# A change to a kernel

A Trainium2 kernel in raw Bass. Each change is traced through the code before it is run; then its result is given, and at the end why.

## The inputs

From the reference program:

~~~python
D_MODEL = 1024
BATCH = 1
SEQ = 256
DEPTH = 2
MEM_LEN = 256
HEAD_DIM = 64
LRU_WIDTH = 256
LRU_BLOCKS = 4
LRU_BLOCK = LRU_WIDTH // LRU_BLOCKS
CONV_WIDTH = 4
LRU_C = 8.0
FOX_HEADS = 8
FOX_WIDTH = FOX_HEADS * HEAD_DIM
RET_HEADS = 4
RET_WIDTH = RET_HEADS * HEAD_DIM
MIX_WIDTH = LRU_WIDTH + FOX_WIDTH + RET_WIDTH
SPLIT_SIZES = (LRU_WIDTH, LRU_WIDTH, FOX_WIDTH, FOX_WIDTH, FOX_WIDTH, FOX_HEADS, RET_WIDTH, RET_WIDTH, RET_WIDTH, RET_WIDTH)
IN_WIDTH = sum(SPLIT_SIZES)
CROSS_HEADS = 4
CROSS_HEAD_DIM = D_MODEL // CROSS_HEADS
D_FF = ((8 * D_MODEL + 3 * 256 - 1) // (3 * 256)) * 256
Q_BLOCK = 128
RET_CHUNK = 128
ROPE_THETA = 10000.0
EPS = 1e-6
NSA_HEADS = 8
NSA_KV_HEADS = 2
CMP_LEN = 32
CMP_STRIDE = 16
CMP_HIDDEN = 256
SLC_LEN = 64
SLC_TOPN = 16
NSA_WINDOW = 512
FORCE_SCORE = 1e4
SB_HEADS = 4
SWA_HEADS = 4
SWA_KV_HEADS = 2
SWA_WINDOW = 128
NUM_BUCKETS = 32
MAX_DISTANCE = 128
N_BIAS_HEADS = NSA_HEADS + SWA_HEADS
D_FF_2 = 2816
NORM_EPS = 1e-6
def setup_inputs(seed=0):
    out = dict(first_inputs(seed))
    for name, value in second_inputs(seed + 1).items():
        if name != "x":
            out[name + "_2"] = value
    return out
def setup_inputs(seed=0):
    import zlib
    import numpy as np
    out = dict(_drawn_inputs(seed))
    spreads = {}
    factors = {'post_mix_g': 2.709,
     'b_rg': 8.0,
     'b_ig': 8.0,
     'pre_cross_g': 3.152,
     'post_cross_g': 2.76,
     'pre_ffn_g': 2.673,
     'post_ffn_g': 3.909,
     'ffn1_norm_2': 8.0,
     'mix_norm_2': 8.0,
     'nsa_q_norm_2': 8.0,
     'nsa_k_norm_2': 8.0,
     'nsa_cmp_k_w1_2': 2.901,
     'nsa_cmp_k_w2_2': 2.865,
     'swa_q_norm_2': 8.0,
     'swa_k_norm_2': 8.0,
     'swa_sinks_2': 42.338,
     'ffn2_norm_2': 8.0}
    for name, (base, spread) in spreads.items():
        noise = np.random.default_rng([zlib.crc32(name.encode()), seed]).standard_normal(out[name].shape)
        drawn = base * np.exp(spread * noise) if base else spread * noise
        out[name] = __import__('jax').numpy.asarray(drawn.astype(out[name].dtype))
    for name, factor in factors.items():
        out[name] = (out[name] * factor).astype(out[name].dtype)
    return out
~~~

## The kernel

This version passes the check below. Parts that the changes do not touch are left out, as marked.

~~~python
from contextlib import ExitStack, contextmanager
import numpy as np
import concourse.bass as bass
from concourse import mybir
F32 = mybir.dt.float32
F32R = mybir.dt.float32r
I32 = mybir.dt.int32
ACT = mybir.ActivationFunctionType
ALU = mybir.AluOpType
AX = mybir.AxisListType
P = 128
D = 1024
KT = D // P
S = 256
ST = S // P
DEPTH = 2
# ... lines 17 to 22 left out
COLS = 256
SLOT = KT * COLS
HK = KT // 2
RING = 4
N_CMP = (S - 32) // 16 + 1
N_CMP0 = (P - 32) // 16 + 1
VEC = 3 * P
# ... lines 30 to 35 stand in the diff
        out[name] = slice(at, at + w)
        at += w
    return out, at
SM1, SM1_W = columns(pre_mix=KT, post_mix=KT, pre_cross=KT, post_cross=KT, pre_ffn=KT, post_ffn=KT,
# ... lines 40 to 45 stand in the diff
class Counter:
    def __init__(self, loops, name, step=1):
        self.loops, self.name, self.step = loops, name, step
        self.sem = loops.nc.alloc_semaphore(name)
        self.done = 0
        loops.counters.append(self)
    def did(self, instruction):
        instruction.then_inc(self.sem, self.step)
        self.done += self.step
        return self.at(self.done)
    def at(self, value):
        return Mark(self, value, tuple(self.loops.open))
    def now(self):
        return self.at(self.done)
class Mark:
# ... lines 61 to 66 stand in the diff
            if per:
                out = loop.i * per + out
        return out
class Loop:
# ... lines 71 to 74 left out
    def adds(self, name):
        return self.known.get(name, 0)
    def keep(self, label, mark):
        self.found["keep " + label] = mark.value - self.start[mark.counter.name]
        self.kept[label] = mark.counter
    def last(self, label, counter):
        off = self.known.get("keep " + label, 0)
        return counter.at(self.start[counter.name] + off - self.adds(counter.name))
class Loops:
    def __init__(self, nc, known, final):
        self.nc, self.known, self.final = nc, known, final
        self.counters, self.open, self.engines, self.n = [], [], [], 0
    @contextmanager
    def run(self, rounds, engines=mybir.ALL_ENGINES):
# ... lines 89 to 92 left out
        for e in self.engines:
            e.passed.clear()
            e.settle()
        with self.nc.Fori(0, rounds, engines=engines) as i:
# ... lines 97 to 100 left out
        for e in self.engines:
            e.passed.clear()
        for c in self.counters:
            add = c.done - loop.start.get(c.name, 0)
            loop.found[c.name] = add
            c.done = loop.start.get(c.name, 0) + rounds * add
# ... lines 107 to 110 left out
class Engine:
    def __init__(self, loops, eng, name):
        self.eng, self.counter, self.passed = eng, Counter(loops, "steps_" + name), {}
        self.settled = loops.nc.alloc_semaphore("settled_" + name)
        loops.engines.append(self)
    def wait(self, *marks):
        for m in marks:
            if m is None:
                continue
            if isinstance(m, (list, tuple)):
                self.wait(*m)
                continue
            key = (m.counter.name, m.loops)
            if m.value <= self.passed.get(key, 0):
                continue
            self.passed[key] = m.value
            self.eng.wait_ge(m.counter.sem, m.number())
    def did(self, instruction):
        return self.counter.did(instruction)
    def settle(self):
        self.eng.sem_inc(self.settled)
    def now(self):
        return self.counter.now()
def build(nc, A, known, final):
    L = Loops(nc, known, final)
    pe, act, dve, pool = (Engine(L, e, n) for e, n in (
        (nc.tensor, "pe"), (nc.scalar, "act"), (nc.vector, "dve"), (nc.gpsimd, "pool")))
    T, AC, V, G = nc.tensor, nc.scalar, nc.vector, nc.gpsimd
    def sb(name, shape, dt=F32):
        return nc.alloc_sbuf_tensor(name, shape, dt)[tuple(slice(None) for _ in shape)]
    def sb_at(name, shape, dt, offset):
        return nc.alloc_sbuf_tensor_at(name, shape, dt, offset=offset)[tuple(slice(None) for _ in shape)]
    base = (nc.sbuf_base + 31) // 32 * 32
    shared = 13 * 2048 + 24 * 1024 + 16384
    nc.alloc_sbuf_tensor("shared", [P, shared // 4 + 16], F32)
    proj = sb_at("proj", [P, 13, 2, COLS], F32, base)
    gates = sb_at("gates", [P, 24, S], F32, base + 13 * 2048)
    hid_hi = sb_at("hid_hi", [P, FT, S], F32R, base)
    hid_lo = sb_at("hid_lo", [P, FT, S], F32R, base + FT * 1024)
    lru_at = [base + 13 * 2048 + n * 2048 for n in range(8)]
    xc, lru_r, lru_i, lru_a, lru_t, lru_u, lru_h, lru_g = (
        sb_at(f"lru{n}", [P, 2, S], F32, at) for n, at in enumerate(lru_at))
    mem_hi = sb_at("mem_hi", [P, KT, S], F32R, base + 13 * 2048 + 24 * 1024)
    mem_lo = sb_at("mem_lo", [P, KT, S], F32R, base + 13 * 2048 + 24 * 1024 + 8192)
    table = sb_at("table", [P, 12, S], F32, base + 13 * 2048 + 24 * 1024)
    raw = [sb(f"raw{r}", [P, HK, COLS]) for r in range(RING)]
    w_hi = [sb(f"w_hi{r}", [P, HK, COLS], F32R) for r in range(RING)]
    w_lo = [sb(f"w_lo{r}", [P, HK, COLS], F32R) for r in range(RING)]
    x = sb("x", [P, KT, S])
    xn = sb("xn", [P, KT, S])
    xn_hi, xn_lo = sb("xn_hi", [P, KT, S], F32R), sb("xn_lo", [P, KT, S], F32R)
    y_hi, y_lo = sb("y_hi", [P, KT, S], F32R), sb("y_lo", [P, KT, S], F32R)
    sq = sb("sq", [P, KT, S])
# ... lines 164 to 170 stand in the diff
    logit = [sb(f"logit{i}", [P, 2, 512]) for i in range(2)]
    probT = [sb(f"probT{i}", [P, 2, 512]) for i in range(2)]
    stat = sb("stat", [P, 8, 32])
    f8 = act_t[0:8]
    tbl34 = sb("tbl34", [34, 12])
    avg = sb("avg", [P, P])
    eps_t = sb("eps_t", [P, 2])
    kv_c = sb("kv_c", [P, 16 + 2 * HD])
    rows_8 = sb_at("rows_8", [8, 8 * P], F32, base + 45056)
    cos, sin = (sb_at(n, [P, S], F32, base + 45056 + 4096 + at) for n, at in (("cos", 0), ("sin", 1024)))
    onehot = sb_at("onehot", [34, VEC], F32, lru_at[3])
    c_late, c_early = xn, sq.rearrange("p a s -> p (a s)")[:, 0:8 * P].rearrange("p (h s) -> p h s", h=8)
    print("left", nc.sbuf_bytes_remaining)
    bank = [nc.alloc_psum_tensor(f"bank{i}", [P, 512], F32)[:, :] for i in range(8)]
    two = lambda b: b.rearrange("p (a s) -> p a s", a=2)
    dense = [two(bank[0]), two(bank[1])]
    acc = [two(bank[i]) for i in range(2, 6)]
    misc = [two(bank[6]), two(bank[7])]
    def c(name):
        return con[:, CON[name]]
    loaded = [Counter(L, f"loaded{r}", 16) for r in range(RING)]
    used = Counter(L, "halves_used")
    hi_done, lo_done = Counter(L, "halves_hi"), Counter(L, "halves_lo")
    stream = A["stream"]
    def load(n, r):
        nc.sync.dma_start(raw[r], stream[bass.ds(n, 1)].rearrange("o p (k c) -> (o p) k c", k=HK)
# ... lines 197 to 203 stand in the diff
    def split():
        for _ in range(2):
            m = hi_done.done
            r = m % RING
            loaded[r].done += 16
            free = used.at(m - RING + 1) if m >= RING else None
            act.wait(loaded[r].now(), free)
            hi = hi_done.did(AC.activation(w_hi[r], raw[r], ACT.Copy))
            dve.wait(hi, free)
            lo_done.did(V.tensor_tensor(w_lo[r], raw[r], w_hi[r].bitcast(F32), ALU.subtract))
    def halves(ahead=True):
        if hi_done.done == used.done:
            split()
        if ahead:
            split()
        for half in range(2):
            m = used.done
            pe.wait(lo_done.at(m + 1))
            yield half, m % RING
            assert used.done == m + 1
# ... lines 224 to 239 left out
    def slot_rows(out, hi, lo, ahead=True):
        for half, r in halves(ahead):
            for rt in range(ST):
                for k in range(HK):
                    m = products(out[:, rt, :], [t[:, half * HK + k, rt * P:(rt + 1) * P] for t in (hi, lo)],
                                 tile(r, k, slice(0, COLS)), half == 0 and k == 0 and rt == 0)
# ... lines 246 to 280 stand in the diff
    eps_set = pool.did(G.memset(eps_t[:, 1:2], 1.0))
    eps, one = eps_t[:, 0:1], eps_t[:, 1:2]
    scale_2 = scale.unsqueeze(1).broadcast_to([P, 2, S])
    def pair_of(b):
# ... lines 285 to 287 left out
    def sum_squares(src_of, after, adder):
        for b in range(4):
            act.wait(after[b])
            m = act.did(AC.activation(sq[:, pair_of(b), :], src_of(b), ACT.Square))
            if b:
                adder.wait(m)
                m = adder.did(adder.eng.tensor_tensor(sq[:, 0:2, :], sq[:, 0:2, :], sq[:, pair_of(b), :], ALU.add))
# ... lines 295 to 301 left out
    def inverse_root(src, w, ready, bias=eps):
        act.wait(ready)
        m = act.did(AC.activation(root_f[:, 0:w], src, ACT.Sqrt, bias=bias))
        dve.wait(m)
        return dve.did(V.reciprocal(rinv_f[:, 0:w], root_f[:, 0:w]))
    def norm_in(gain, hi, lo, update, free):
# ... lines 308 to 311 left out
        for b in range(5):
            if b < 4:
                updated.append(update(b))
                act.wait(updated[b])
                for k in (2 * b, 2 * b + 1):
                    m = act.did(AC.activation(hi[:, k, :], x[:, k, :], ACT.Copy, scale=gain[:, k:k + 1]))
# ... lines 318 to 342 left out
    def norm_add(gain, ready, scaled=False):
        load_sqrt()
        if scaled:
            m = dve.did(V.scalar_tensor_tensor(root[:, 1, :], root[:, 0, :], EPS, root[:, 0, :], ALU.mult, ALU.mult))
        ms = mean_square(sum_squares(lambda b: acc[b], ready, dve), misc[0][:, 0, :])
        if scaled:
            dve.wait(m, ms)
            m = dve.did(V.tensor_tensor(root[:, 1, :], misc[0][:, 0, :], root[:, 1, :], ALU.add))
            r = inverse_root(root[:, 1, :], S, m, 0.0)
        else:
            r = inverse_root(misc[0][:, 0, :], S, ms)
        def update(b):
            dve.wait(r)
            for k in (2 * b, 2 * b + 1):
                n = dve.did(V.scalar_tensor_tensor(sq[:, k, :], acc[b][:, k % 2, :], gain[:, k:k + 1],
                                                   rinv[:, 0, :], ALU.mult, ALU.mult))
            dve.wait(n)
            return dve.did(V.tensor_tensor(x[:, pair_of(b), :], x[:, pair_of(b), :], sq[:, pair_of(b), :], ALU.add))
        return update
# ... lines 362 to 366 left out
    def ffn(gain, update, last_ahead, free=None):
        before = [pe.now(), act.now(), dve.now()]
# ... lines 369 to 374 left out
        def silu(got):
            dve.wait(got, dve.now())
# ... lines 377 to 388 left out
        got = gate(fed)
        dve.wait(norm_scale(summed))
        read0, gated = silu(got)
        with L.run(FF // COLS - 1) as loop:
            pe.wait(loop.last("up read", dve.counter))
            up = slot_T(dense[1], xn_hi, xn_lo)
            loop.keep("up read", hidden(loop.i, up, loop.last("gated", act.counter)))
            pe.wait(loop.last("gate read", dve.counter))
# ... lines 397 to 399 left out
        pe.wait(dve.now(), act.now())
        hidden(FF // COLS - 1, slot_T(dense[1], xn_hi, xn_lo), act.now())
        pe.wait(dve.now(), act.now())
# ... lines 403 to 413 left out
        with L.run((n - 3) // 2) as loop:
# ... lines 415 to 417 left out
        if last_ahead:
            split()
        m = used.done
        pe.wait(lo_done.at(m + 2))
        complete = []
        for ct in range(KT):
            for k in range(2):
                mm = down_tile(n - 1, k, (m + k) % RING, ct)
                if ct == KT - 1:
                    used.did(mm)
            if ct % 2:
                complete.append(used.now() if ct == KT - 1 else pe.did(mm))
# ... lines 430 to 434 left out
    act.wait(mem_in, eps_set, con_in)
    dve.wait(con_in)
    pe.wait(avg_set)
    ms = mean_square(sum_squares(lambda b: xn[:, pair_of(b), :], [mem_in] * 4, dve), misc[0][:, 0, :])
    r = inverse_root(misc[0][:, 0, :], S, ms)
    dve.wait(r, mem_in)
    for b in range(4):
        for k in (2 * b, 2 * b + 1):
            n = dve.did(V.scalar_tensor_tensor(xn[:, k, :], xn[:, k, :], mem_g[:, k:k + 1], rinv[:, 0, :],
                                               ALU.mult, ALU.mult))
        act.wait(n)
        h = act.did(AC.activation(mem_hi[:, pair_of(b), :], xn[:, pair_of(b), :], ACT.Copy))
        dve.wait(h)
        mem_ready = dve.did(V.tensor_tensor(mem_lo[:, pair_of(b), :], xn[:, pair_of(b), :],
                                            mem_hi[:, pair_of(b), :].bitcast(F32), ALU.subtract))
    TWO_PI = 2 * np.pi
    C1 = 6.28125
# ... lines 452 to 458 stand in the diff
    p0 = dve.did(V.tensor_scalar(ang, posf, c("inv_freq"), None, ALU.mult))
    dve.wait(p0)
    for out, quarter in ((sin, 0.0), (cos, 0.25)):
        m = dve.did(V.tensor_scalar(turn, ang, 1.0 / TWO_PI, quarter, ALU.mult, ALU.add))
        for k in (MAGIC, -MAGIC):
            dve.wait(m)
            m = dve.did(V.tensor_scalar(turn, turn, k, None, ALU.add))
        dve.wait(m)
        m = dve.did(V.scalar_tensor_tensor(red, turn, -C1, ang, ALU.mult, ALU.add))
        for k in (C2, C3):
            dve.wait(m)
            m = dve.did(V.scalar_tensor_tensor(red, turn, -k, red, ALU.mult, ALU.add))
        dve.wait(m)
        m = dve.did(V.tensor_scalar(red, red, quarter * TWO_PI, float(np.float32(3.1415925)), ALU.add, ALU.min))
        dve.wait(m)
        m = dve.did(V.tensor_scalar(red, red, -float(np.float32(3.1415925)), None, ALU.max))
        act.wait(m)
        trig = act.did(AC.activation(out, red, ACT.Sin))
        dve.wait(trig)
    def tap(name, ap, ready):
        if name in A:
            pool.wait(ready)
            t = Counter(L, "tap_" + name, 16)
            m = t.did(G.dma_start(A[name], ap))
# ... lines 483 to 487 left out
    def out_rows(dst, r, got):
        act.wait(got)
        for rt in range(ST):
            m = act.did(AC.activation(dst[:, rt, :], dense[r][:, rt, :], ACT.Copy, scale=scale_col[:, rt:rt + 1]))
        return m
    def causal_values(out, v_of, pT, first=True, last=True):
        T.matmul(out, v_of(0), pT[:, 0:S], start=first, stop=False, skip_group_check=True)
        return T.matmul(out[:, P:S], v_of(1), pT[:, S:S + P], start=False, stop=last, skip_group_check=True)
    def slot_of(t, n):
# ... lines 497 to 511 stand in the diff
        dve.wait(norm_scale(summed, True))
        got.append(slot_T(dense[1], xn_hi, xn_lo))
        for r in range(2):
            out_T(proj[:, r, :, :], r, got[r])
        with L.run(3) as loop:
            for r in range(2):
                pe.wait(loop.last(f"out{r}", dve.counter))
                loop.keep(f"out{r}", out_T(slot_of(proj, loop.i * 2 + (2 + r)), r, slot_T(dense[r], xn_hi, xn_lo)))
        pe.wait(dve.now())
# ... lines 521 to 525 left out
        z = dve.did(V.tensor_tensor(f8[:, 0, :], dense[1][0:8, 0, :], scale[0:8, :], ALU.mult))
        act.wait(z)
        a = act.did(AC.activation(f8[:, 1, :], f8[:, 0, :], ACT.Abs, bias=small[0:8, SM1["fox_b"]]))
        dve.wait(z, a)
        z = dve.did(V.tensor_scalar(f8[:, 0, :], f8[:, 0, :], small[0:8, SM1["fox_b"]], 0.0, ALU.add, ALU.min))
        act.wait(a)
        a = act.did(AC.activation(f8[:, 1, :], f8[:, 1, :], ACT.Exp, scale=-1.0))
        act.wait(a)
        a = act.did(AC.activation(f8[:, 1, :], f8[:, 1, :], ACT.Ln, bias=one[0:8]))
# ... lines 535 to 537 left out
        m = dve.did(V.tensor_tensor_scan(f8[:, 1, :], ones_row, f8[:, 0, :], 0.0, ALU.mult, ALU.add))
# ... lines 539 to 548 left out
        for ct in range(2):
            w = lambda n: small[:, SM1["conv_w"].start + 2 * n + ct:SM1["conv_w"].start + 2 * n + ct + 1]
            m = dve.did(V.tensor_scalar(xc[:, ct, :], lx[:, ct, :], w(3), sm("conv_b")[:, ct:ct + 1], ALU.mult, ALU.add))
# ... lines 552 to 602 left out
        for h in range(8):
            pe.wait(read.get(h - 2))
            nsel = rows_8[:, h * P:(h + 1) * P]
            m = pe.did(T.matmul(acc[2 + h % 2][:, 0, :], nsel, f8[:, 1, :], start=True, stop=True))
            dve.wait(m)
            dve.did(V.tensor_tensor(c_late[:, h, :], acc[2 + h % 2][:, 0, :], c("causal"), ALU.add))
            read[h] = dve.did(V.tensor_tensor(c_early[:, h, :], acc[2 + h % 2][:, 0, 0:P],
                                              c("causal")[:, P:S], ALU.add))
        def fox_scores(h):
            q, k = proj[head_rows(h), h // 4, (h // 2) % 2, :], proj[head_rows(h), 2 + h // 4, (h // 2) % 2, :]
            out = acc[h % 2].rearrange("p a s -> p (a s)")
            pe.wait(scored.get(h - 2))
# ... lines 615 to 617 left out
        def fox_softmax(h, ready):
            src = acc[h % 2].rearrange("p a s -> p (a s)")
            lg = logit[h % 2][:, 0, :]
            s4 = stat[:, 0:4, 16 + 2 * (h % 2):18 + 2 * (h % 2)]
            dve.wait(ready, transposed.get(h - 2))
            dve.settle()
            dve.did(V.tensor_tensor_reduce(lg[:, 0:S], src[:, 0:S], c_late[:, h, :], 1.0, LOWEST, ALU.add, ALU.max, s4[:, 0, 0:1]))
            m = dve.did(V.tensor_tensor_reduce(lg[:, S:S + P], src[:, S:S + P], c_early[:, h, :], 1.0, LOWEST,
                                               ALU.add, ALU.max, s4[:, 0, 1:2]))
# ... lines 627 to 630 left out
            act.did(AC.activation(lg[:, 0:S], lg[:, 0:S], ACT.Exp, bias=s4[:, 1, 0:1], scale=0.125,
                                  accum_out=s4[:, 2, 0:1]))
            m = act.did(AC.activation(lg[:, S:S + P], lg[:, S:S + P], ACT.Exp, bias=s4[:, 1, 1:2], scale=0.125,
# ... lines 634 to 639 left out
        def causal_transpose(n, lg, dst_bank, dst, ready, free):
            pe.wait(ready, free)
            for to, frm in ((0, S), (1, 0), (2, P)):
                m = T.transpose(dst_bank[:, to * P:(to + 1) * P], lg[:, frm:frm + P], c("ident"))
            m = pe.did(m)
            transposed[n] = m
# ... lines 646 to 651 stand in the diff
                probs[n] = fox_softmax(n, s)
            if 1 <= n < 9:
                h = n - 1
                pTs[h] = causal_transpose(h, logit[h % 2][:, 0, :], bank[4 + h % 2], probT[h % 2][:, 0, :],
                                          probs[h], valued.get(h - 2))
            if n >= 2:
                h = n - 2
                o = misc[(h // 2) % 2][:, 0, :]
                pe.wait(pTs[h], ysplit.get(h // 2 - 2))
                v = lambda kt: proj[:, 10 + h // 4, kt, (h % 4) * HD:(h % 4 + 1) * HD]
                valued[h] = pe.did(causal_values(o[head_rows(h), :], v, probT[h % 2][:, 0, :]))
# ... lines 663 to 668 left out
        for n, src in enumerate((rq, rk)):
# ... lines 670 to 674 left out
            dve.wait(act.now())
            a1 = dve.did(V.tensor_tensor(dst, src, cos.unsqueeze(1).broadcast_to([P, 2, S]), ALU.mult))
            a2 = dve.did(V.tensor_tensor(other, misc[n], sin.unsqueeze(1).broadcast_to([P, 2, S]), ALU.mult))
            dve.wait(a2)
            rot_done.append(dve.did(V.tensor_tensor(dst, dst, other, ALU.add)))
        pe.wait(rot_done[1])
        read = {}
        for h in range(4):
            q, k = lru_a[head_rows(h), h // 2, :], lru_t[head_rows(h), h // 2, :]
            b = acc[h % 2].rearrange("p a s -> p (a s)")
            pe.wait(read.get(h - 2))
            T.matmul(b[:, 0:S], k[:, 0:P], q[:, :], start=True, stop=True)
            m = pe.did(T.matmul(b[:, S:S + P], k[:, P:S], q[:, P:S], start=True, stop=True))
            dve.wait(m, read.get(("v", h - 2)))
            dec = con[:, CON["decay"].start + h * S:CON["decay"].start + (h + 1) * S]
            dve.did(V.tensor_tensor(probT[h % 2][:, 0, 0:S], b[:, 0:S], dec, ALU.mult))
# ... lines 691 to 714 left out
        got = out_projection(y_hi, y_lo, ret_done, None)
        update = norm_add(sm("post_mix"), got)
        fed, summed = norm_in(sm("pre_cross"), xn_hi, xn_lo, update, None)
        for n in range(4):
            pe.wait(free.get(n))
# ... lines 720 to 725 left out
        for form, first in ((slot_T, 4), (slot_rows, 8)):
            with L.run(2) as loop:
                for r in range(2):
                    pe.wait(loop.last(f"out{r}", act.counter))
# ... lines 730 to 733 left out
            pe.wait(act.now())
        scored, transposed, valued, ysplit, probs, pTs = {}, {}, {}, {}, {}, {}
        for n in range(4 + 2):
            if n < 4:
                h = n
                pe.wait(scored.get(h - 2))
# ... lines 740 to 745 left out
                dve.wait(m, scored.get(h - 2))
# ... lines 747 to 749 left out
                act.wait(m, transposed.get(h - 2))
                for rt in range(2):
                    m = act.did(AC.activation(logit[h % 2][:, 0, rt * S:(rt + 1) * S], acc[h % 2][:, rt, :], ACT.Exp,
                                              bias=s4[:, 1, rt:rt + 1], scale=0.0625, accum_out=s4[:, 2, rt:rt + 1]))
# ... lines 754 to 757 left out
                for rt in range(2):
                    probs[h] = dve.did(V.tensor_scalar(logit[h % 2][:, 0, rt * S:(rt + 1) * S],
                                                       logit[h % 2][:, 0, rt * S:(rt + 1) * S],
                                                       s4[:, 3, rt:rt + 1], None, ALU.mult))
            if 1 <= n < 5:
                h = n - 1
                pe.wait(probs[h], pTs.get(h - 1))
                for kt in range(2):
                    for rt in range(2):
                        m = T.transpose(bank[4 + h % 2][:, kt * S + rt * P:kt * S + (rt + 1) * P],
                                        logit[h % 2][:, 0, rt * S + kt * P:rt * S + (kt + 1) * P], c("ident"))
                transposed[h] = pe.did(m)
                act.wait(transposed[h], valued.get(h - 2))
                pTs[h] = act.did(AC.activation(probT[h % 2][:, 0, :], bank[4 + h % 2], ACT.Copy))
            if n >= 2:
                h = n - 2
                pe.wait(pTs[h], ysplit.get(h - 2))
                for dt in range(2):
                    for kt in range(2):
                        m = T.matmul(misc[h % 2][:, dt, :], proj[:, 8 + h, kt, dt * P:(dt + 1) * P],
                                     probT[h % 2][:, 0, kt * S:(kt + 1) * S], start=kt == 0, stop=kt == 1)
# ... lines 779 to 785 stand in the diff
        tap("t_x3", x, x_ready)
    got_table = Counter(L, "got_table", 16)
    pool.wait(skew_out, pe.now())
    by_row = A["skew"][P - 1:P - 1 + P * (12 * VEC - 1)].rearrange("(p v) -> p v", v=12 * VEC - 1)
    got_table.did(G.dma_start(table[:, 0:11, :], by_row[:, 0:11 * VEC].rearrange("p (h v) -> p h v", v=VEC)[:, :, 0:S]))
    table_in = got_table.did(G.dma_start(table[:, 11, :], by_row[:, 11 * VEC:11 * VEC + S]))
    got_y2 = x_ready
# ... lines 793 to 803 stand in the diff
            got = ffn(gain, update, last_ahead, free)
            def add(b):
                dve.wait(got[b])
                m = dve.did(V.scalar_tensor_tensor(sq[:, pair_of(b), :], acc[b], 0.5, scale_2, ALU.mult, ALU.mult))
                dve.wait(m)
                return dve.did(V.tensor_tensor(x[:, pair_of(b), :], x[:, pair_of(b), :], sq[:, pair_of(b), :], ALU.add))
            return add
        update = half_ffn(sm("ffn1"), lambda b: None, True)
        fed, summed = norm_in(sm("mix"), xn_hi, xn_lo, update, pe.now())
# ... lines 813 to 818 left out
        got = slot_T(dense[0], xn_hi, xn_lo, fed=fed)
# ... lines 820 to 836 left out
        def squares(tiles, ready):
# ... lines 838 to 840 left out
            act.wait(ready, squares_read.get(n - 4))
            return n, act.did(AC.activation(dst, tiles, ACT.Square))
        squares_read, roots_read = {}, {}
        def head_norm(tiles, gain, squared):
# ... lines 845 to 847 left out
            pe.wait(m, roots_read.get(n - 2))
# ... lines 849 to 868 left out
        def cmp_blocks(which, ready):
            src = proj[:, 3, which, :]
            dve.wait(ready, parts.get(0))
# ... lines 872 to 884 left out
        def cmp_hidden(which, part):
            pe.wait(parts[which], parts.get(("hid", 0)))
# ... lines 887 to 937 left out
        got = swa_kv(dense[1], xn_hi, xn_lo)
# ... lines 939 to 941 left out
        for rt in range(ST):
            m = act.did(AC.activation(proj[:, 7, 1, rt * P:(rt + 1) * P], dense[1][:, 1, rt * P:(rt + 1) * P], ACT.Copy,
                                      scale=scale_col[:, rt:rt + 1]))
# ... lines 945 to 964 left out
        for rt in range(ST):
            gate_ready = act.did(AC.activation(gate24[:, rt, :], bank[4][:, rt * 24:(rt + 1) * 24], ACT.Sigmoid,
                                               scale=scale_col[:, rt:rt + 1]))
# ... lines 968 to 978 left out
        for e in (pe, act, dve):
            e.wait(pe.now(), act.now(), dve.now())
        def nsa_scores(h):
# ... lines 982 to 984 left out
            pe.wait(scored.get(h - 1))
# ... lines 986 to 995 left out
        def nsa_exps(h, ready):
            lg = logit[h % 2]
            s6 = stat[:, 0:4, 8 * (h % 2):8 * (h % 2) + 6]
            dve.wait(ready, transposed.get(h - 2))
# ... lines 1000 to 1026 left out
        def nsa_transpose(h, ready):
            lg = logit[h % 2]
            pe.wait(ready, pTs.get(h - 1))
            for b in range(2):
                for to, frm in ((0, S), (1, 0), (2, P)):
                    mm = T.transpose(bank[4 + b][:, to * P:(to + 1) * P], lg[:, b, frm:frm + P], c("ident"))
            T.transpose(bank[6][0:N_CMP0, 0:P], lg[:, 0, CE], c("ident"))
            mm = T.transpose(bank[6][0:N_CMP, P:S], lg[:, 0, CL], c("ident"))
            transposed[h] = pe.did(mm)
            act.wait(transposed[h], valued.get(h - 2))
            dve.wait(transposed[h], valued.get(h - 2))
            cp = sq[0:N_CMP, h % 2, :]
            act.did(AC.activation(cp[0:N_CMP0, 0:P], bank[6][0:N_CMP0, 0:P], ACT.Copy))
            act.did(AC.activation(cp[:, P:S], bank[6][0:N_CMP, P:S], ACT.Copy))
            a = act.did(AC.activation(probT[h % 2][:, 0, 0:384], bank[4][:, 0:384], ACT.Copy))
            d = dve.did(V.tensor_copy(probT[h % 2][:, 1, 0:384], bank[5][:, 0:384]))
            pTs[h] = [a, d]
        def nsa_values(h):
            g, t = h // 4, h % 4
            pr = slice(g * HD, (g + 1) * HD)
            o = bank[7][pr, 0:S]
            cp = sq[0:N_CMP, h % 2, :]
            pe.wait(pTs[h], ysplit.get(h - 1))
            for b in range(2):
                v = lambda kt: proj[:, 8, kt, b * P + g * HD:b * P + (g + 1) * HD]
                causal_values(o, v, probT[h % 2][:, b, :], b == 0, False)
            T.matmul(o[:, 0:P], vc[0:N_CMP0, pr], cp[0:N_CMP0, 0:P], start=False, stop=False, skip_group_check=True)
            valued[h] = pe.did(T.matmul(o[:, P:S], vc[:, pr], cp[:, P:S], start=False, stop=True, skip_group_check=True))
            ysplit[h] = split_out(y_hi[pr, t, :], y_lo[pr, t, :], o, valued[h])
        for n in range(8 + 2):
# ... lines 1057 to 1062 stand in the diff
                nsa_transpose(n - 1, w)
            if n >= 2:
                nsa_values(n - 2)
        nsa_end = [pe.now(), act.now(), dve.now()]
# ... lines 1067 to 1069 left out
        def swa_scores(h):
            g, t = h // 2, h % 2
            pr = slice(g * HD, (g + 1) * HD)
            q, k, out = proj[pr, 6, t, :], proj[pr, 7, 0, :], bank[2]
            pe.wait(scored.get(h - 1))
            T.matmul(out[:, 0:S], q[:, P:S], k, start=True, stop=True)
            return pe.did(T.matmul(out[:, S:S + P], q[:, 0:P], k[:, 0:P], start=True, stop=True))
        def swa_exps(h, ready):
            out, lg, s4 = bank[2], logit[0][:, h % 2, :], stat[:, 0:4, 16 + 4 * (h % 2):18 + 4 * (h % 2)]
            e2 = stat[:, 0, 18 + 4 * (h % 2):20 + 4 * (h % 2)]
            sink = sm("sinks")[:, h:h + 1]
            dve.wait(ready, transposed.get(h - 2))
            dve.settle()
            dve.did(V.tensor_tensor_reduce(lg[:, 0:S], out[:, 0:S], table[:, 8 + h, :], 1.0, LOWEST,
                                           ALU.add, ALU.max, s4[:, 0, 0:1]))
            m = dve.did(V.tensor_tensor_reduce(lg[:, S:S + P], out[:, S:S + P], table[:, 8 + h, P:S], 1.0, LOWEST,
                                               ALU.add, ALU.max, s4[:, 0, 1:2]))
# ... lines 1087 to 1092 left out
            act.did(AC.activation(e2, s4[:, 1, :], ACT.Exp, bias=sink))
            act.did(AC.activation(lg[:, 0:S], lg[:, 0:S], ACT.Exp, bias=s4[:, 1, 0:1], scale=0.125,
                                  accum_out=s4[:, 2, 0:1]))
            return act.did(AC.activation(lg[:, S:S + P], lg[:, S:S + P], ACT.Exp, bias=s4[:, 1, 1:2], scale=0.125,
                                         accum_out=s4[:, 2, 1:2]))
        def swa_weights(h, ready):
            lg, s4 = logit[0][:, h % 2, :], stat[:, 0:4, 16 + 4 * (h % 2):18 + 4 * (h % 2)]
# ... lines 1100 to 1107 left out
        def swa_transpose(h, ready):
            pe.wait(ready, pTs.get(h - 1))
# ... lines 1110 to 1112 left out
            act.wait(transposed[h], valued.get(h - 2))
            pTs[h] = act.did(AC.activation(probT[0][:, h % 2, 0:384], bank[4][:, 0:384], ACT.Copy))
        def swa_values(h):
# ... lines 1116 to 1118 left out
            pe.wait(pTs[h], ysplit.get(h - 1))
# ... lines 1120 to 1124 left out
        def sb_scores(h):
            q, k, b = proj[head_rows(h), 4, h // 2, :], proj[head_rows(h), 5, h // 2, :], bank[3]
            pe.wait(read.get(("z", h - 1)))
            T.matmul(b[:, 0:S], k[:, 0:P], q, start=True, stop=True)
            return pe.did(T.matmul(b[:, S:S + P], k[:, P:S], q[:, P:S], start=True, stop=True))
        def sb_softplus(h, ready):
            b = bank[3]
            act.wait(ready, read.get(("w", h - 1)))
# ... lines 1133 to 1145 left out
        def sb_sums(h, ready):
            ab = bank[5]
            pe.wait(ready, read.get(("a", h - 1)))
# ... lines 1149 to 1157 left out
            act.wait(m, read.get(("v", h - 2)))
            read[("w", h)] = act.did(AC.activation(probT[1][:, h % 2, 0:384], zt, ACT.Exp))
        def sb_values(h):
            o = bank[7]
            pe.wait(read[("w", h)], read.get(("y", h // 2 - 1)))
# ... lines 1163 to 1184 left out
        pe.wait(sb_done, act.now(), dve.now())
        for e in (act, dve):
            e.wait(pe.now(), act.now(), dve.now())
        up_banks = [dense[0], dense[1], acc[0]]
        with L.run(2) as loop:
            for half in range(2):
                b = loop.i * 4 + half * 2
                before = loop.last("merged1", dve.counter) if half == 0 else low
# ... lines 1193 to 1201 left out
                act.wait(gates_read if half else loop.last("gates_read1", dve.counter))
                g3 = [act_t, root, rinv]
                for n in range(3):
                    sg = act.did(AC.activation(g3[n], gates[:, bass.ds(b + 8 * n, 2), :], ACT.Sigmoid))
# ... lines 1206 to 1211 left out
                m = dve.did(V.tensor_tensor(t3[0], t3[0], t3[1], ALU.add))
                dve.wait(m)
                m = dve.did(V.tensor_tensor(t3[0], t3[0], t3[2], ALU.add))
                act.wait(m)
                hh = act.did(AC.activation(xn_hi[:, bass.ds(b, 2), :], t3[0], ACT.Copy))
                dve.wait(hh)
                low = dve.did(V.tensor_tensor(xn_lo[:, bass.ds(b, 2), :], t3[0],
                                              xn_hi[:, bass.ds(b, 2), :].bitcast(F32), ALU.subtract))
                if half:
                    loop.keep("merged1", low)
                    loop.keep("gates_read1", gates_read)
        got = out_projection(xn_hi, xn_lo, [dve.now(), act.now()], None)
# ... lines 1224 to 1230 stand in the diff
    stored = Counter(L, "stored", 16)
    out_done = stored.did(G.dma_start(A["out"], x))
    pool.wait(out_done)
    return L
def constants():
    out = np.zeros((P, CON_W), np.float32)
    i, j = np.arange(P)[:, None], np.arange(P)[None, :]
# ... lines 1238 to 1240 left out
    rot = np.zeros((P, P), np.float32)
# ... lines 1242 to 1247 left out
    out[:, CON["causal"]] = np.where(P + i - np.arange(S)[None, :] >= 0, 0, BIG)
    out[:, CON["strict"]] = i < j
    out[:, CON["strict_add"]] = np.where(i < j, 0, BIG)
    gamma = 1 - 2.0 ** (-5.0 - np.arange(4))
    diff = j - i
    for h in range(4):
        diag = np.where(diff >= 0, gamma[h] ** np.maximum(diff, 0), 0)
        out[:, CON["decay"]][:, h * S:(h + 1) * S] = np.concatenate([diag, gamma[h] ** (P + diff)], 1) * HD ** -0.5
    half = HD // 2
    out[:, CON["inv_freq"]] = (np.float32(10000.0) ** (-(np.arange(P) % half).astype(np.float32) / half))[:, None]
    out[:, CON["late"]] = (np.arange(P) >= 31)[:, None]
    early = np.zeros((34, EARLY_W), np.float32)
    for h in range(8):
        early[h, EARLY["nsel"].start + h * P:EARLY["nsel"].start + (h + 1) * P] = -1
    dist = S - 1 - np.arange(VEC)
    big = 16 + (np.log(np.maximum(dist, 1).astype(np.float32) / 16) / np.float32(np.log(8)) * 16).astype(np.int32)
    bucket = np.where(np.maximum(dist, 0) < 16, np.maximum(dist, 0), np.minimum(big, 31))
    onehot = early[:, EARLY["onehot"]]
    onehot[bucket, np.arange(VEC)] = 1
    onehot[32] = dist < 0
    onehot[33] = dist >= P
    return out, early
def lay_out(a):
    def feature_major(t):
        return np.ascontiguousarray(t.reshape(S, KT, P).transpose(2, 1, 0)).reshape(P, KT * S)
    def cols(v):
# ... lines 1274 to 1280 stand in the diff
            stream[at[0]] = block[:, half * SLOT // 2:(half + 1) * SLOT // 2]
            at[0] += 1
    def dense(w):
        for c in range(0, w.shape[1], COLS):
            put(pair(w[:, c:c + COLS]))
    def ffn(gate, up, down):
        for c in range(0, FF, COLS):
            put(pair(gate[:, c:c + COLS]))
# ... lines 1289 to 1296 stand in the diff
            [256, 256, 512, 512, 512, 8, 256, 256, 256, 256])[:-1], axis=1)
        for part in (fq, fk, rq, rk, rg, lx, ly):
            dense(part)
        f = np.zeros((D, COLS), np.float32)
        f[:, 0:8] = ff
        put(pair(f))
        dense(fv)
        dense(rv)
# ... lines 1305 to 1311 stand in the diff
        for name, src in (("conv_b", "conv_b"), ("b_rg", "b_rg"), ("b_ig", "b_ig"), ("lam", "lru_lambda")):
            s[:, SM1[name]] = cols(a[src][l])
        s[0:8, SM1["fox_b"]] = a["fox_b_f"][l][:, None]
        for name in ("w_rg", "w_ig"):
# ... lines 1316 to 1318 left out
    for l in range(DEPTH):
        ffn(a["ffn1_w_gate_2"][l], a["ffn1_w_up_2"][l], a["ffn1_w_down_2"][l])
        w = a["w_in_2"][l]
        (nq, nkc, nvc, nks, nvs, nkw, nvw, ngate, sq, sk, sv, wq, wk, wv, bgate) = np.split(w, np.cumsum(
            [512, 128, 128, 128, 128, 128, 128, 24, 256, 256, 256, 256, 128, 128, 3072])[:-1], axis=1)
        by_group8 = np.concatenate([np.arange(h * HD, (h + 1) * HD) for t in range(4) for h in (t, t + 4)])
        by_group4 = np.concatenate([np.arange(h * HD, (h + 1) * HD) for t in range(2) for h in (t, t + 2)])
        dense(nq[:, by_group8])
        dense(np.concatenate([nks, nkw], 1))
        dense(np.concatenate([nkc, nvc], 1))
# ... lines 1329 to 1334 left out
        dense(np.concatenate([wk, wv], 1))
        dense(w1["v", 0])
        dense(np.concatenate([nvs, nvw], 1))
        dense(w1["v", 1])
        dense(sv)
        dense(bgate)
        up = np.concatenate([a["w_up_nsa_2"][l][by_group8], a["w_up_sb_2"][l], a["w_up_swa_2"][l][by_group4]], 0)
# ... lines 1342 to 1348 stand in the diff
                          ("swa_k", "swa_k_norm_2")):
            s[:, SM2[name]] = np.concatenate([a[src][l]] * 2)[:, None]
        s[:, SM2["sinks"]] = a["swa_sinks_2"][l][None, :]
        s[:, SM2["cmp_pos"]] = a["nsa_cmp_pos_2"][l].reshape(16, P).T
# ... lines 1353 to 1355 left out
    assert at[0] == 2 * N_SLOTS
    con, early = constants()
    con[:, CON["mem_g"]] = cols(a["mem_norm_g"])
    bias = np.zeros((34, 12), np.float32)
    bias[0:32] = a["rel_bias_2"]
    bias[32] = BIG / 8
    bias[33, 8:] = BIG / 8
# ... lines 1363 to 1369 stand in the diff
    A = {n: nc.dram_tensor("in_" + n, a.shape, mybir.dt.from_np(a.dtype), kind="ExternalInput").ap()
         for n, a in arrays.items()}
    for n in ("x", "mem"):
        A[n] = A[n].rearrange("p (k s) -> p k s", k=KT)
    A["out"] = nc.dram_tensor("out", (P, KT, S), F32, kind="ExternalOutput").ap()
    A["skew"] = nc.dram_tensor("skew", (P * 12 * VEC,), F32, kind="Internal").ap()
    for n, shape in TAPS.items():
        A[n] = nc.dram_tensor(n, shape, F32, kind="ExternalOutput").ap()
    build(nc, A, known, final)
def kernel(**inputs):
    import concourse.bacc as bacc
    from concourse.bass_utils import run_bass_kernel_spmd
    arrays = lay_out({n: np.asarray(v) for n, v in inputs.items()})
    known = {}
    for final in (False, True):
        nc = bacc.Bacc("TRN2", target_bir_lowering=False, num_devices=1)
        program(nc, arrays, known, final)
    r = run_bass_kernel_spmd(nc, [{"in_" + n: v for n, v in arrays.items()}], core_ids=[0])
    out = r.results[0]["out"].reshape(P, KT, S)
    return np.ascontiguousarray(out.transpose(2, 1, 0)).reshape(1, S, D)
~~~

## The check

Each version is built for the chip and then run in the instruction-level simulator with its race detector on. The run must end, and the outputs must be finite and agree with the reference within bounds. A version can fail by a data race, a semaphore race, a deadlock, NaN or inf, wrong values, a read of memory that it has not written, or a refusal by the build. The simulator fills memory that was never written with NaN and refuses most reads of bytes that still belong to an earlier tile.

## Change 1, to the kernel above

~~~diff
--- before.py
+++ after.py
@@ -30,6 +30,7 @@
 B1_SLOTS = 13 + 4 + 4 + 4 + 4 + 4 + 2 * (FF // COLS) + FT // 2
 B2_SLOTS = 2 * (2 * (FF // COLS) + FT // 2) + 10 + 12 + 4 + 4 + 4
 N_SLOTS = DEPTH * (B1_SLOTS + B2_SLOTS)
+PADDED = (N_SLOTS + 2) // 2 * 2
 def columns(**widths):
     at, out = 0, {}
     for name, w in widths.items():
@@ -40,6 +41,7 @@
                      conv_w=8, conv_b=2, b_rg=2, b_ig=2, lam=2, fox_b=1, w_rg=256, w_ig=256)
 SM2, SM2_W = columns(ffn1=KT, mix=KT, ffn2=KT, nsa_q=1, nsa_k=1, swa_q=1, swa_k=1, sinks=4,
                      cmp_pos=16, w2k=128, w2v=128, w_gate=KT * 24)
+SM_W = max(SM1_W, SM2_W)
 CON, CON_W = columns(ident=P, blk=P, tri=P, rot=P, causal=S, strict=P, decay=4 * S, strict_add=P, inv_freq=1,
                      late=1, mem_g=KT)
 EARLY, EARLY_W = columns(onehot=VEC, nsel=8 * P)
@@ -61,6 +63,7 @@
     def __init__(self, counter, value, loops):
         self.counter, self.value, self.loops = counter, value, loops
     def number(self):
+        assert self.value > 0 or not self.loops or not self.counter.loops.final
         out = self.value
         for loop in self.loops:
             per = loop.adds(self.counter.name)
@@ -164,7 +167,7 @@
     con = sb("con", [P, CON_W])
     ones = sb("ones", [P, P])
     ones_row = sb("ones_row", [8, S])
-    small = sb("small", [P, max(SM1_W, SM2_W)])
+    small = sb("small", [P, SM_W])
     root, rinv = sb("root", [P, 2, S]), sb("rinv", [P, 2, S])
     scale, scale_col = sb("scale", [P, S]), sb("scale_col", [P, 4])
     act_t = sb("act_t", [P, 2, S])
@@ -197,7 +200,7 @@
                           ).then_inc(loaded[r].sem, 16)
     for r in range(RING):
         load(r, r)
-    with nc.Fori(1, 2 * N_SLOTS // RING, engines=[mybir.EngineType.SP]) as i:
+    with nc.Fori(1, 2 * PADDED // RING, engines=[mybir.EngineType.SP]) as i:
         for r in range(RING):
             nc.sync.wait_ge(lo_done.sem, i * RING + (r - RING + 1))
             load(i * RING + r, r)
@@ -246,35 +249,32 @@
             got = used.did(m)
         return got
     got_con, got_x, got_small = Counter(L, "got_con", 16), Counter(L, "got_x", 16), Counter(L, "got_small", 16)
-    got_con.did(G.dma_start(rows_8, A["early"][0:8, EARLY["nsel"]]))
-    got_con.did(G.dma_start(onehot, A["early"][0:34, EARLY["onehot"]]))
-    con_in = got_con.did(G.dma_start(con, A["con"]))
-    x_in = got_x.did(G.dma_start(x, A["x"]))
-    got_mem = Counter(L, "got_mem", 16)
-    mem_in = got_mem.did(G.dma_start(xn, A["mem"]))
-    got_pos = Counter(L, "got_pos", 16)
+    got_mem, got_pos, got_bias = Counter(L, "got_mem", 16), Counter(L, "got_pos", 16), Counter(L, "got_bias", 16)
+    con_in = got_con.did(AC.dma_start(con, A["con"]))
+    mem_in = got_mem.did(AC.dma_start(xn, A["mem"]))
+    x_in = got_x.did(AC.dma_start(x, A["x"]))
+    small_next = logit[1].rearrange("p a c -> p (a c)")[:, 0:SM_W]
+    def fetch_small(n):
+        return got_small.did(G.dma_start(small_next, A["small"][bass.ds(n, 1)].rearrange("o p c -> (o p) c")))
+    got_small.did(G.dma_start(small_next, A["small"][0]))
     pos_raw = stat.rearrange("p a b -> p (a b)").bitcast(I32)
     pos_in = got_pos.did(G.dma_start(pos_raw, A["positions"]))
-    got_bias = Counter(L, "got_bias", 16)
     bias_in = got_bias.did(G.dma_start(tbl34, A["rel_bias"]))
+    early_in = got_bias.did(G.dma_start(onehot, A["early"][0:34, EARLY["onehot"]]))
+    early_in = got_bias.did(G.dma_start(rows_8, A["early"][0:8, EARLY["nsel"]]))
     ones_set = pool.did(G.memset(ones, 1.0))
     avg_set = pool.did(G.memset(avg, 1.0 / D))
     row_set = pool.did(G.memset(ones_row, 1.0))
-    bcast = sb_at("bcast", [34, 12, P], F32, lru_at[0])
-    dve.wait(bias_in, ones_set)
-    for h in range(12):
-        m = dve.did(V.tensor_scalar(bcast[:, h, :], ones[0:34, :], tbl34[:, h:h + 1], 8.0, ALU.mult, ALU.mult))
-    pe.wait(con_in, m)
+    def bias_vectors():
+        pe.wait(early_in)
+        m = pe.did(T.matmul(bank[1][0:12, 0:VEC], tbl34, onehot, start=True, stop=True))
+        act.wait(m)
+        m = act.did(AC.activation(vec_sb, bank[1][0:12, 0:VEC], ACT.Copy, scale=8.0))
+        pool.wait(m)
+        return wrote_vec.did(G.dma_start(A["skew"].rearrange("(p h v) -> h p v", h=12, v=VEC),
+                                         vec_sb.unsqueeze(1).broadcast_to([12, P, VEC])))
     wrote_vec = Counter(L, "wrote_vec", 16)
-    vec_sb = sb_at("vec_sb", [P, 12, VEC], F32, base)
-    vec_out = {}
-    for h in range(12):
-        pe.wait(vec_out.get(h - 2))
-        m = pe.did(T.matmul(bank[h % 2][:, 0:VEC], bcast[:, h, :], onehot, start=True, stop=True))
-        dve.wait(m)
-        vec_out[h] = dve.did(V.tensor_copy(vec_sb[:, h, :], bank[h % 2][:, 0:VEC]))
-    pool.wait(vec_out[11])
-    skew_out = wrote_vec.did(G.dma_start(A["skew"].rearrange("(p h v) -> p h v", h=12, v=VEC), vec_sb))
+    vec_sb = logit[0][0:12, 0, 0:VEC]
     root_f = root.rearrange("p a s -> p (a s)")
     rinv_f = rinv.rearrange("p a s -> p (a s)")
     pool.did(G.memset(eps_t[:, 0:1], EPS))
@@ -452,7 +452,7 @@
     C2 = float((np.array([TWO_PI - C1], np.float32).view(np.uint32) & np.uint32(0xfffff000)).view(np.float32)[0])
     C3 = float(TWO_PI - C1 - C2)
     MAGIC = 1.5 * 2.0 ** 23
-    posf, ang, turn, red = (logit[1][:, n // 2, (n % 2) * S:(n % 2 + 1) * S] for n in range(4))
+    posf, ang, turn, red = (probT[1][:, n // 2, (n % 2) * S:(n % 2 + 1) * S] for n in range(4))
     dve.wait(pos_in)
     p0 = dve.did(V.tensor_copy(posf, pos_raw))
     dve.wait(p0)
@@ -497,15 +497,17 @@
         return t[:, bass.ds(n, 1), :, :].rearrange("p o a s -> p (o a) s")
     def head_rows(h):
         return slice((h % 2) * HD, (h % 2 + 1) * HD)
-    act.wait(skew_out)
+    def start_layer():
+        dve.wait(got_small.now(), pe.now(), act.now(), pool.now())
+        m = dve.did(V.tensor_copy(small, small_next))
+        for e in (dve, act, pe, pool):
+            e.wait(m, pe.now(), act.now(), pool.now())
+    skew_out = bias_vectors()
+    split()
     with L.run(DEPTH) as layer:
         l = layer.i
         sm = lambda name: small[:, SM1[name]]
-        pool.wait(pe.now(), act.now(), dve.now())
-        small_in = got_small.did(G.dma_start(small[:, 0:SM1_W], A["small1"][bass.ds(l, 1)].rearrange("o p c -> (o p) c")))
-        for e in (dve, act, pe):
-            e.wait(small_in, pe.now(), act.now(), dve.now(), pool.now())
-        split()
+        start_layer()
         free = {0: dve.now(), 1: dve.now()}
         fed, summed = norm_in(sm("pre_mix"), xn_hi, xn_lo, lambda b: x_in, None)
         got = [slot_T(dense[0], xn_hi, xn_lo, fed=fed)]
@@ -646,6 +648,7 @@
             act.wait(m, free)
             return act.did(AC.activation(dst[:, 0:384], dst_bank[:, 0:384], ACT.Copy))
         scored, transposed, valued, ysplit, probs, pTs = {}, {}, {}, {}, {}, {}
+        dve.wait(skew_out)
         for n in range(8 + 2):
             if n < 8:
                 s = fox_scores(n)
@@ -779,7 +782,9 @@
                 valued[h] = pe.did(m)
                 ysplit[h] = split_out(y_hi[:, 2 * h:2 * h + 2, :], y_lo[:, 2 * h:2 * h + 2, :], misc[h % 2], valued[h])
         got = out_projection(y_hi, y_lo, ysplit[3], None)
-        got = ffn(sm("pre_ffn"), norm_add(sm("post_cross"), got), False)
+        pool.wait(got)
+        fetch_small(l + 1)
+        got = ffn(sm("pre_ffn"), norm_add(sm("post_cross"), got), True)
         update = norm_add(sm("post_ffn"), got, True)
         for b in range(4):
             x_ready = update(b)
@@ -793,11 +798,7 @@
     with L.run(DEPTH) as layer:
         l = layer.i
         sm = lambda name: small[:, SM2[name]]
-        pool.wait(pe.now(), act.now(), dve.now())
-        small_in = got_small.did(G.dma_start(small[:, 0:SM2_W], A["small2"][bass.ds(l, 1)].rearrange("o p c -> (o p) c")))
-        for e in (dve, act, pe):
-            e.wait(small_in, pe.now(), act.now(), dve.now(), pool.now(), table_in)
-        split()
+        start_layer()
         wg = sm("w_gate").rearrange("p (k n) -> p k n", k=KT)
         wg_ready = dve.did(V.tensor_tensor(wg, wg, sm("mix").unsqueeze(2).broadcast_to([P, KT, 24]), ALU.mult))
         def half_ffn(gain, update, last_ahead, free=None):
@@ -1057,6 +1058,8 @@
             if 1 <= n < 9:
                 w = nsa_weights(n - 1, e)
             if n < 8:
+                if n == 0:
+                    dve.wait(table_in)
                 e = nsa_exps(n, nsa_scores(n))
                 gate_slot(n)
             if 1 <= n < 9:
@@ -1224,7 +1227,9 @@
         def add(b):
             dve.wait(got[b])
             return dve.did(V.tensor_tensor(x[:, pair_of(b), :], x[:, pair_of(b), :], acc[b], ALU.add))
-        update = half_ffn(sm("ffn2"), add, False, got[3])
+        pool.wait(got)
+        fetch_small(l + (DEPTH + 1))
+        update = half_ffn(sm("ffn2"), add, True, got[3])
         for b in range(4):
             update(b)
     pool.wait(dve.now())
@@ -1274,7 +1279,7 @@
         return v.reshape(-1, P).T
     def pair(w):
         return w.reshape(-1, P, w.shape[1]).transpose(1, 0, 2).reshape(P, -1)
-    stream = np.zeros((2 * N_SLOTS, P, SLOT // 2), np.float32)
+    stream = np.zeros((2 * PADDED, P, SLOT // 2), np.float32)
     at = [0]
     def put(block):
         for half in range(2):
@@ -1289,8 +1294,7 @@
             put(pair(up[:, c:c + COLS]))
         for j in range(FT // 2):
             put(pair(down[2 * j * P:2 * (j + 1) * P]))
-    small1 = np.zeros((DEPTH, P, SM1_W), np.float32)
-    small2 = np.zeros((DEPTH, P, SM2_W), np.float32)
+    small = np.zeros((2 * DEPTH + 1, P, SM_W), np.float32)
     for l in range(DEPTH):
         w = a["w_in"][l]
         lx, ly, fq, fk, fv, ff, rq, rk, rv, rg = np.split(w, np.cumsum(
@@ -1305,7 +1309,7 @@
         for name in ("w_out", "w_cq", "w_ck", "w_cv", "w_co"):
             dense(a[name][l])
         ffn(a["w_gate"][l], a["w_up"][l], a["w_down"][l])
-        s = small1[l]
+        s = small[l]
         for name in ("pre_mix", "post_mix", "pre_cross", "post_cross", "pre_ffn", "post_ffn"):
             s[:, SM1[name]] = cols(a[name + "_g"][l])
         s[:, SM1["conv_w"]] = np.concatenate([cols(a["conv_w"][l, n]) for n in range(4)], 1)
@@ -1342,7 +1346,7 @@
         dense(up)
         dense(a["w_out_2"][l])
         ffn(a["ffn2_w_gate_2"][l], a["ffn2_w_up_2"][l], a["ffn2_w_down_2"][l])
-        s = small2[l]
+        s = small[DEPTH + l]
         for name, src in (("ffn1", "ffn1_norm_2"), ("mix", "mix_norm_2"), ("ffn2", "ffn2_norm_2")):
             s[:, SM2[name]] = cols(a[src][l])
         for name, src in (("nsa_q", "nsa_q_norm_2"), ("nsa_k", "nsa_k_norm_2"), ("swa_q", "swa_q_norm_2"),
@@ -1363,7 +1367,7 @@
     return {
         "stream": stream, "x": feature_major(a["x"]), "mem": feature_major(a["mem"]),
         "positions": np.ascontiguousarray(np.broadcast_to(a["positions"].reshape(1, S), (P, S))),
-        "rel_bias": bias, "con": con, "early": early, "small1": small1, "small2": small2,
+        "rel_bias": bias, "con": con, "early": early, "small": small,
     }
 TAPS = {}
 def program(nc, arrays, known, final):
~~~

### Trace

1. Hunks in order.
- `PADDED`: stream length constant. `SM_W`: common width of the small-parameter table. `number()`: an assertion.
- `small` keeps its width. The SP loop runs to `2 * PADDED // RING`.
- Preamble: con, mem and x move to ACT-queue DMAs; `small_next` aliases `logit[1]`; `rows_8` and `onehot` now count on `got_bias`; the twelve-head bias loop becomes one matmul into `bank[1]`, with `vec_sb` in `logit[0]`.
- Angle scratch moves to `probT[1]`. `start_layer` replaces both barriers; one `split()` sits before the loops.
- `dve.wait(skew_out)` before fox; `fetch_small` before each last ffn, with `last_ahead` True; `table_in` is waited at NSA n == 0.
- Host: `stream` padded, `small` merged to 2*DEPTH+1 rows.

2. Slot count. D_FF = 2816, taken as FF, gives FF // COLS = 11 and FT = 22 if FT counts 128-row tiles. B1 = 33+22+11 = 66, B2 = 66+34 = 100, N_SLOTS = 332, PADDED = 334. The stream holds 668 halves. `Fori(1, 167)` loads halves 4..667, in bounds. Last trip i = 166, r = 3: `wait_ge(lo_done.sem, 664)`. Splits total 2 + 132*2 + 200*2 = 666, so the wait is met. Halves 664 and 665 are loaded with zeros and split; 666 and 667 are loaded and never read. No hang.

3. Does moving `split()` break the ring across trips? The first trip enters with hi_done = 2, used = 0; each B1 trip adds 132 to both, a multiple of 4, so the traced r = m % 4 holds. The in-layer first split has m = 2, 3 and `free = None`; on trip 1 it is really halves 134 and 135, overwriting slots last used by 130 and 131. Is ACT ordered after those PE reads? The last matmul increments `used`, not `pe`, but `norm_add` of post_ffn waits on got before its squares, and DVE runs `update` after that. `start_layer` puts a DVE copy m behind those, and ACT waits on m. So the reuse is ordered by the barrier.

4. The split at a layer's tail: with used.done = u and hi_done.done = u+2, `split()` takes m = u+2 and u+3, and waits on used u-1 and u. Both are already issued before the last down tile, so ACT does not wait on work behind itself. B2 starts at used 264, hi 266: `used.at(263)` is positive and carries the loop term. The first slot of a trip waits `lo_done.at(m + 1)`: trip 1 of B1 needs 133, and the previous tail supplies 134.

5. The new assertion. `wait` skips any mark with value <= passed, default 0, before calling `number()`, so it only sees positive values there. Could the removed DVE and PE steps (24 and 11) make some `loop.last` value nonpositive and silently skip a wait? The preamble still leaves dozens of DVE steps (norm, memory split, over fifteen trig steps), and the first inner loop adds only a few per trip: `start + off - adds` stays positive in the printed places.

6. `got_small`: initial fetch gives 16. B1 trip 0 waits 16 and reads row 0; `fetch_small(1)` gives 32, awaited by trip 1 (16 + 16*1); `fetch_small(2)` gives 48, awaited by B2 trip 0, row DEPTH+0. B2 fetches rows 3 and 4; row 4 exists as padding. Each DMA follows the previous one's consumption, since pool waits on the copy m. The Trainium skill's DMA page warns about two DMAs in flight on one semaphore; that does not occur here. The last fetch has no reader.

7. Width and alias: SM1_W = 48+16+1+512 = 577, SM2_W = 24+4+4+16+128+128+192 = 496, so 577 of the 1024 columns of `logit[1]`. Who still touches `logit[1]` when the fetch lands? B1: `pool.wait(got)`, got being the projection after cross attention; PE's transposes of `logit[1]` precede it in PE order, and the softmax writes precede those transposes. B2: the projection waits on DVE and ACT `now()`. The bodies of `hidden` and `silu` are partly left out, so their scratch is not visible; no printed line of ffn names `logit`.

8. `start_layer` overwrites `small`. DVE waits for pe, act and pool totals, which cover readers there. DVE's own readers: the last visible one in B1 is the post_ffn product, whose mark n is waited before the x add. In B2, printed readers lie far earlier. After the copy all four engines wait on m. RAW closed.

9. Shared `got_bias`: three DMAs run to 16, 32, 48. Could 48 be met early? Only when all three have fully counted; the single printed user waits 48 through `early_in`. `tbl34`, `onehot` and `rows_8` are therefore written before the PE matmul, and before the fox matmul that reads `rows_8` on the same engine.

10. The new matmul: stationary [34, 12], moving [34, 384], output [12, 384] in one bank (1536 of 2048 bytes). ACT copies with scale 8, a power of two, so the product equals the former pre-scaling unless it overflows. The DMA source is [12, 128 with step 0, 384] and the destination is h, p, v with matching counts; every skew element is named once, and a source may repeat per the Trainium skill's DMA page. `vec_sb` and `wrote_vec` are bound before `bias_vectors()` is called.

11. Removed waits. PE lost `con_in`: DVE still runs `dve.wait(con_in)`, and PE waits on DVE's m in `start_layer` before the fox and transpose uses. The `ones_set` path: `pe.wait(avg_set)` names a later pool step, and `pool.now()` covers `ones_row`. `bank[1]` is rewritten by the layer only after PE waits `act.now()`. ACT-queue con, mem and x are each waited by their marks, as before.

12. `act.wait(skew_out)` is gone. `vec_sb` no longer lies in proj, but `logit[0]` is still read by the DMA. Its first printed writer is DVE's reduce in `fox_softmax`, behind `dve.wait(skew_out)`; ACT's Exp follows that. The omitted LRU lines cannot be inspected. `onehot` in the `lru_at[3]` space is read by PE before the barrier.

13. `table_in`: `table` covers base+51200 onward, past gates' end (26624+24576 = 51200) and hid's end (45056). Its printed readers are SWA reduces on DVE, after `dve.wait(table_in)`; the omitted NSA part has a DVE wait at n == 0 ahead of its call. The DMA waits `skew_out` and `pe.now()`, so the PE reads of mem_hi and mem_lo are finished.

14. Angle scratch in `probT[1]`: posf, ang, turn and red each take 256 columns of its 1024. `logit[1]` had to be vacated, since the initial fetch fills it from the start; no printed preamble line still writes there.

15. Weighing: no printed line yields a fault. The riskiest new access is the prefetch into `logit[1]` during the last ffn, closed by `pool.wait(got)` and by `got_small.now()` in `start_layer`; the leftover doubt is unseen scratch in ffn and LRU. The forecast is a pass.

Verdict before the run: it passes the check (chance of passing: 83 in 100).

### Result

The version failed with a semaphore race.

~~~text
SemaphoreRace: The program ends on core 0 but no engine of the core is ordered after these semaphore increments. Wait for each on core 0 before the program ends (a plain Pool drain also waits for Pool's own DMAs):
  semaphore $110 loaded2: SP (I-106) (incremented it to 2672)
  semaphore $111 loaded3: SP (I-114) (incremented it to 2672)
~~~

## Trying a fix

The message names the final increments of `loaded2` and `loaded3`, made by SP's `load`. `PADDED` is 334, so 668 halves are loaded, 167 per ring slot, and each semaphore ends at 167 * 16 = 2672. The calls of `split()` take 666 halves, 0 to 665. ACT therefore waits for 2672 on slots 0 and 1, but only for 2656 on slots 2 and 3. Halves 666 and 667, added by `range(RING)` under the new bound `2 * PADDED // RING`, land with no engine behind them. The repair can order an engine after all of them. Pool's closing wait suits, and keeps the prefetch. The last `fetch_small` is likewise unread: the message spares it, but an explicit wait can go there too.

~~~diff
--- before.py
+++ after.py
@@ -1236,5 +1236,5 @@
     stored = Counter(L, "stored", 16)
     out_done = stored.did(G.dma_start(A["out"], x))
-    pool.wait(out_done)
+    pool.wait(out_done, got_small.now(), [ring.at(16 * (2 * PADDED // RING)) for ring in loaded])
     return L
 def constants():
~~~

Pool now waits for 2672 on all four `loaded` semaphores and for 80 on `got_small`, so every increment named is ordered before the end. Each value is the exact total of increments, and the marks are made outside any loop, so no loop term is added. A deadlock is unlikely, because SP's last `load` waits only for `lo_done` 664 of 666. The remaining risk is a wrong value hidden behind the first fault. Chance of passing: 88 in 100.

The patched version passed the check.

The run confirms that the closing wait orders the late increments; the patched version was not run on a chip. It is a cure: Pool really waits, and the surplus loads stay. It gives up nothing of the change. A wait on the SP queue after its `Fori` would be another place; it was not run. What spared the last `fetch_small` is not shown, and no drain is printed.

## Why change 1 failed

The decisive rule is the message's, here for DMAs: some engine must be ordered after each DMA's semaphore increment before the program ends. Before the change, 664 loads met 664 splits, so no load was left over.

Halves 666 and 667 hold zeros that nobody reads, so outputs are not threatened. The Trainium skill's DMA page asks that a DMA semaphore be 0 at first use; what a late increment at kernel end does on a chip is unclear (not run).

The trace in hindsight. Step 2 held the arithmetic of the fault and closed it on the wrong question. It states that halves "666 and 667 are loaded and never read" and ends "No hang". It checked bounds and SP's own wait on `lo_done`, and took a load without a reader as harmless. It did not ask who waits for the completion increments of those loads. A search of the printed lines for waits on `loaded` gives only `split()`, which would have shown the remainder.

Step 6 leaves the same gap with "The last fetch has no reader". That fetch is issued on Pool, which likely explains why it was not reported; SP's loads have no such cover. The patched version waits for both. Step 15's "no printed line yields a fault" is therefore false. The slot arithmetic itself is borne out by the message's total.

To carry over. When a prefetch stream is padded or run further ahead, count for each ring slot the DMA issues against the waits on their completion semaphore, to the program's end. Under this checker every DMA's semaphore increment, that of a load nobody reads included, needs an engine ordered after it before the program ends; by the message, a plain Pool drain also gives this for Pool's own DMAs.
